# A change to a kernel

A Trainium2 kernel in Tile. Each change is traced through the code before it is run; then its result is given, and at the end why.

## The inputs

From the reference program:

~~~python
D_MODEL = 1024
BATCH = 1
SEQ = 512
DEPTH = 1
HEAD_DIM = 64
N_DIFF_HEADS = D_MODEL // 256
DIFF_WIDTH = N_DIFF_HEADS * 2 * HEAD_DIM
N_NAT_HEADS = D_MODEL // 128
NAT_WIDTH = N_NAT_HEADS * HEAD_DIM
MIX_WIDTH = DIFF_WIDTH + NAT_WIDTH
GRID_W = 64
NAT_KH_MAX = 8
NAT_KW = 16
Q_BLOCK = 128
N_EXPERTS = 32
TOP_K = 4
D_FF_EXPERT = D_MODEL
SWIGLU_LIMIT = 7.0
SWIGLU_ALPHA = 1.702
MOE_BLOCK = 128
RMS_EPS = 1e-6
kernel_name = "hybrid_diffattn_natten_moe_encoder"
_drawn_inputs = setup_inputs
def setup_inputs(seed: int = 0) -> dict:
    key = jax.random.key(seed)
    ks = jax.random.split(key, 24)
    f32 = jnp.float32
    D, F = D_MODEL, D_FF_EXPERT
    n = lambda k, shape, s: jax.random.normal(k, shape, f32) * s
    return {
        "x": n(ks[0], (BATCH, SEQ, D), 1.0),
        "c": n(ks[1], (BATCH, D), 1.0),
        "w_ada": n(ks[2], (DEPTH, D, 6 * D), 0.5 * D ** -0.5),
        "b_ada": n(ks[3], (DEPTH, 6 * D), 0.02),
        "g_pre_mix": 1.0 + n(ks[4], (DEPTH, D), 0.02),
        "g_post_mix": 1.0 + n(ks[5], (DEPTH, D), 0.02),
        "w_in": n(ks[6], (DEPTH, D, 3 * MIX_WIDTH), D ** -0.5),
        "w_out": n(ks[7], (DEPTH, MIX_WIDTH, D), MIX_WIDTH ** -0.5),
        "lam_q1": n(ks[8], (DEPTH, HEAD_DIM), 0.1),
        "lam_k1": n(ks[9], (DEPTH, HEAD_DIM), 0.1),
        "lam_q2": n(ks[10], (DEPTH, HEAD_DIM), 0.1),
        "lam_k2": n(ks[11], (DEPTH, HEAD_DIM), 0.1),
        "g_subln": 1.0 + n(ks[12], (DEPTH, 2 * HEAD_DIM), 0.02),
        "nat_rpb": n(ks[13], (DEPTH, N_NAT_HEADS, 2 * NAT_KH_MAX - 1, 2 * NAT_KW - 1), 0.02),
        "g_pre_ffn": 1.0 + n(ks[14], (DEPTH, D), 0.02),
        "g_post_ffn": 1.0 + n(ks[15], (DEPTH, D), 0.02),
        "w_router": n(ks[16], (DEPTH, D, N_EXPERTS), D ** -0.5),
        "b_router": n(ks[17], (DEPTH, N_EXPERTS), 0.01),
        "w1": n(ks[18], (DEPTH, N_EXPERTS, D, 2 * F), D ** -0.5),
        "b1": n(ks[19], (DEPTH, N_EXPERTS, 2 * F), 0.01),
        "w2": n(ks[20], (DEPTH, N_EXPERTS, F, D), F ** -0.5),
        "b2": n(ks[21], (DEPTH, N_EXPERTS, D), 0.01),
    }
def setup_inputs(seed=0):
    import zlib
    import numpy as np
    out = dict(_drawn_inputs(seed))
    spreads = {}
    factors = {'g_pre_mix': 4.667,
     'g_post_mix': 4.234,
     'lam_k1': 6.26,
     'lam_q2': 6.278,
     'g_subln': 3.871,
     'nat_rpb': 8.0,
     'g_post_ffn': 8.0,
     'b_router': 3.171,
     'b1': 8.0,
     'b2': 8.0}
    for name, (base, spread) in spreads.items():
        noise = np.random.default_rng([zlib.crc32(name.encode()), seed]).standard_normal(out[name].shape)
        drawn = base * np.exp(spread * noise) if base else spread * noise
        out[name] = __import__('jax').numpy.asarray(drawn.astype(out[name].dtype))
    for name, factor in factors.items():
        out[name] = (out[name] * factor).astype(out[name].dtype)
    return out
~~~

## The kernel

This version passes the check below. Parts that the changes do not touch are left out, as marked.

~~~python
import math
from contextlib import ExitStack
import concourse.bass as bass
import concourse.tile as tile
from concourse import mybir
from concourse._compat import with_exitstack
from concourse.masks import make_identity
F32 = mybir.dt.float32
F32R = mybir.dt.float32r
BF16 = mybir.dt.bfloat16
I32 = mybir.dt.int32
U32 = mybir.dt.uint32
AF = mybir.ActivationFunctionType
ALU = mybir.AluOpType
AX = mybir.AxisListType
PSUM = bass.MemoryType.PSUM
DRAM = bass.MemoryType.DRAM
P = 128
D = 1024
L = 512
KT = D // P
NT = L // P
NE = 32
TOPK = 4
EPS = 1e-6
NEG = -1.0e30
# ... lines 27 to 33 stand in the diff
PAIRS = (11, 22)
RANKS = [r for r in range(NE) if r not in (2, 3)]
for n, p in enumerate(PAIRS):
    RANKS.insert(p, 2 + n)
# ... lines 38 to 42 left out
LOOP_AT = 2
LEAD = 3
@with_exitstack
def encoder_layer(ctx: ExitStack, tc: tile.TileContext, x, c, w_ada, b_ada, g_pre_mix, g_post_mix,
# ... lines 47 to 49 left out
    ENG = mybir.EngineType
    xr = x[0].rearrange("(r i c) d -> i r c d", r=8, i=4)
    outr = out[0].rearrange("(r i c) d -> i r c d", r=8, i=4)
    cp = ctx.enter_context(tc.tile_pool(name="cp", bufs=1))
    rawa = ctx.enter_context(tc.tile_pool(name="rawa", bufs=RING_A))
    drp = ctx.enter_context(tc.tile_pool(name="drp", bufs=1, space=DRAM))
# ... lines 56 to 81 left out
    def rstd(pool, st):
        for _ in rstd_steps(pool, st):
            pass
    adaw = w_ada[0].rearrange("(k p) n -> p k n", p=P)
    winv = w_in[0].rearrange("(k p) n -> p k n", p=P)
    rings = [rawa]
    class Feed:
        def __init__(self):
# ... lines 90 to 96 stand in the diff
            self.n += 1
            w = rings[ring].tile([P, 2048], F32, tag="raw%d" % int(ring), name="raw")
            o = 0
            for src in srcs:
                src = src() if callable(src) else src
                n = 1
                for d in src.shape[1:]:
                    n *= d
                if len(src.shape) == 3 and src.shape[0] == 8:
                    n = D
# ... lines 107 to 113 stand in the diff
            got, w = self.ready.pop(0)
            assert got == name, (got, name)
            return w
    feed = Feed()
# ... lines 118 to 149 left out
    ident = cp.tile([P, P], F32, name="ident")
    make_identity(nc, ident)
    mod_d = drp.tile([4, 4 * D], F32, name="mod_d")
    mod_r = drp.tile([4 * D], F32, name="mod_r")
    x1 = cp.tile([P, NT, D], F32, name="x1")
    mixT = x1.rearrange("p t (k q) -> p k t q", k=KT)
    tri = cp.tile([P, P], BF16, name="tri")
    allone = cp.tile([P, P], BF16, name="allone")
# ... lines 158 to 163 left out
    def iota(dst, pattern, base=0, rows=0):
        nc.gpsimd.iota(dst, pattern=pattern, base=base, channel_multiplier=rows, allow_small_or_imprecise_dtypes=True)
    slotno = cp.tile([P, 2, P], BF16, name="slotno")
# ... lines 167 to 173 left out
    iota(eval_, [[0, P]], rows=1)
    trash = cp.tile([P, 1], F32, name="trash")
    iota(trash, [[0, 1]], base=L, rows=1)
    emask = cp.tile([P, NE], F32, name="emask")
    group = cp.tile([P, 1], F32, name="group")
    rowe = cp.tile([P, 2], F32, name="rowe")
# ... lines 180 to 182 left out
        rs = slice(r * NE, (r + 1) * NE)
# ... lines 184 to 186 left out
    right = ctx.enter_context(ExitStack())
    wo = []
    with ExitStack() as m:
# ... lines 190 to 194 left out
        m.enter_context(tc.manual_schedule(engines={ENG.PE, ENG.SP}))
        st = m.enter_context(tc.tile_pool(name="st", bufs=1))
        rows = st.tile([4 * KT, P], F32, name="rows")
# ... lines 198 to 202 left out
        for _ in range(RING_A):
# ... lines 204 to 229 left out
            rs = st.tile([P, NT], F32, name="rs")
# ... lines 231 to 243 left out
                    tp = pp.tile([P, 4, P], F32, tag="T", name="tp")
# ... lines 245 to 279 left out
        nc.gpsimd.iota(pi, pattern=[[0, 1]], base=0, channel_multiplier=1)
# ... lines 281 to 352 left out
            wh = pj.tile([P, KT, 256], F32R, tag="wh", name="wh")
            wl = pj.tile([P, KT, 256], F32R, tag="wl", name="wl")
# ... lines 355 to 375 left out
            ps = pp.tile([P, NT, P], F32, tag="T", name="ps")
# ... lines 377 to 477 left out
                tp = pp.tile([P, 4, P], F32, tag="T", name="tp")
# ... lines 479 to 528 left out
                    tp = pp.tile([P, 4, P], F32, tag="T", name="tp")
# ... lines 530 to 548 left out
        def prepare_out():
            right.close()
            wop = right.enter_context(tc.tile_pool(name="wop", bufs=1, side="right", reuse_waits="tile"))
# ... lines 552 to 555 left out
            for q in range(4):
                wo.append((wop.tile([P, 2, D], F32R, name="wh%d" % q), wop.tile([P, 2, D], F32R, name="wl%d" % q)))
                w = feed.take("wo").rearrange("p (k n) -> p k n", k=2)
                for j in range(2):
                    split(wo[q][0][:, j, :], wo[q][1][:, j, :], w[:, j, :])
                    if j == 0:
                        yield
# ... lines 563 to 569 stand in the diff
        b = stream()
        later = prepare_out()
        pieces = [(Diff if i < 16 else Nat)(i // 4, i % 4) for i in range(32)]
        tiles = 0
# ... lines 574 to 588 left out
        subs = [subln(h) for h in range(4)]
        for i in range(32 + 3):
# ... lines 591 to 600 left out
            for half in range(2):
                n = int(owed / (2 - half))
                project(n if i < 28 else 1)
                owed -= n
                if half == 0 and 0 <= i - 2 < 32:
# ... lines 606 to 615 stand in the diff
            subs.pop(0)
        for _ in later:
            pass
    xp = ctx.enter_context(tc.tile_pool(name="xp", bufs=1, reuse_waits="tile"))
    gf = xp.tile([P, D], F32, name="gf")
    packed = xp.tile([P, NT, 4, NE], BF16, name="packed")
    h2_d = drp.tile([L, D], F32, name="h2_d")
    f_d = drp.tile([L + P, D], F32, name="f_d")
    gx = [xp.tile([P, D], F32, name="gx%d" % i) for i in range(2)]
# ... lines 625 to 684 stand in the diff
                mh = mo.tile([P, 4, P], F32R, name="mh")
# ... lines 686 to 730 stand in the diff
                for j in range(4):
# ... lines 732 to 779 stand in the diff
            while u + n < NE and RANKS[u + n] == RANKS[u] + n and HEIGHTS[u + n] == HEIGHTS[u]:
                n += 1
# ... lines 782 to 812 stand in the diff
        e3 = m.enter_context(tc.tile_pool(name="e3", bufs=4, reuse_waits="tile"))
        pa = m.enter_context(tc.tile_pool(name="pa", bufs=6, space=PSUM, reuse_waits="tile"))
        pt = m.enter_context(tc.tile_pool(name="pt", bufs=2, space=PSUM, reuse_waits="tile"))
        def positions(pos, chosen, cols):
            n = cols.stop - cols.start
            ps = pt.tile([P, 512], F32, tag="tp", name="ps")
            pv = ps[:, :NT * n].rearrange("p (t e) -> p t e", t=NT)
            for t in range(NT):
                for u in range(t):
                    nc.tensor.matmul(pv[:, t, :], allone, chosen[:, u, 0, cols], start=(u == 0), stop=False)
                nc.tensor.matmul(pv[:, t, :], tri, chosen[:, t, 0, cols], start=(t == 0), stop=True)
            nc.vector.scalar_tensor_tensor(out=pos, in0=pv, scalar=1.0, in1=chosen[:, :, 0, cols], op0=ALU.add, op1=ALU.mult)
            nc.vector.tensor_scalar(pos, pos, -1.0, None, ALU.add)
        def counts(chosen, name):
            ps = pt.tile([P, 512], F32, tag="tp", name="ps")
            for u in range(NT):
                nc.tensor.matmul(ps[:, :NE], allone, chosen[:, u, 0, :], start=(u == 0), stop=(u == NT - 1))
            cnt = e1.tile([P, NE], F32, name=name)
            nc.vector.tensor_copy(cnt, ps[:, :NE])
# ... lines 832 to 853 stand in the diff
            col = e1.tile([P, 1], F32, name="col")
            nc.vector.scalar_tensor_tensor(out=cnt, in0=cnt, scalar=float(NE), in1=erow, op0=ALU.mult, op1=ALU.subtract)
            for e in range(STATIC):
                nc.vector.memset(cnt[:, e:e + 1], float((STATIC - e) << 20))
            nc.vector.scalar_tensor_tensor(out=tmp, in0=cnt, scalar=1.0, in1=emask, op0=ALU.mult, op1=ALU.mult, accum_out=col)
            more = e1.tile([P, NE], BF16, name="more")
            nc.vector.tensor_scalar(more, cnt, col, None, ALU.is_lt)
            yield
            ps = pt.tile([P, 512], F32, tag="tp", name="ps")
            nc.tensor.matmul(ps[:, :NE], allone[:NE, :], more[:NE, :], start=True, stop=True)
            nc.vector.scalar_tensor_tensor(out=tmp, in0=ps[:, :NE], scalar=1.0, in1=emask, op0=ALU.mult, op1=ALU.mult,
                                           accum_out=col)
# ... lines 866 to 870 left out
            ps = pt.tile([P, 512], F32, tag="tp", name="ps")
# ... lines 872 to 877 left out
            ps = pt.tile([P, 512], F32, tag="tp", name="ps")
            for t in range(NT):
                nc.tensor.matmul(ps[:, t * P:(t + 1) * P], pk[:, t, :], move, start=True, stop=True)
            nc.scalar.activation(aux.rearrange("p t j e -> p (t j e)"), ps, AF.Copy)
            ps = pt.tile([P, 512], F32, tag="tp", name="ps")
            nc.tensor.matmul(ps[:, :NE], eval_, move[:NE, :NE], start=True, stop=True)
            nc.vector.tensor_copy(permf, ps[:, :NE])
            nc.vector.tensor_copy(perm_i, permf)
            yield
# ... lines 887 to 893 stand in the diff
            yield
            nblk = e1.tile([P, NE], F32, name="nblk")
            nc.vector.tensor_tensor(out=cnt, in0=cnt, in1=held, op=ALU.subtract)
            nc.vector.tensor_scalar(nblk, cnt, 0.0, None, ALU.is_gt)
            for lim in (128.0, 256.0, 384.0):
                nc.vector.tensor_scalar(tmp, cnt, lim, None, ALU.is_gt)
# ... lines 900 to 923 stand in the diff
            def slots(self):
                self.oh = e2.tile([P, NT, P], BF16, name="oh")
# ... lines 926 to 944 stand in the diff
                for t in range(NT):
                    nc.tensor.matmul(ps[:h, :3], self.oh[:, t, :h], self.gates(t), start=(t == 0), stop=(t == NT - 1))
                ls = e2.tile([P, 3], F32, name="ld")[:h]
                nc.scalar.activation(ls, ps[:h, :3], AF.Copy)
                self.gt = e3.tile([P, 1], F32, name="gt")[:h]
                nc.gpsimd.tensor_scalar(self.gt, ls[:, 0:1], ls[:, 1:2], ls[:, 2:3], ALU.add, ALU.add)
            def xt(self, q):
                if q == 0:
                    self.xh = e2.tile([P, KT, P], F32R, name="xh")[:, :, :self.h]
                    self.xl = e2.tile([P, KT, P], F32R, name="xl")[:, :, :self.h]
                    self.gh, self.gl, self.hp, self.yp = {}, {}, {}, {}
                tp = pt.tile([P, 4, P], F32, tag="tp", name="tp")[:, :, :self.h]
                for j in range(4):
                    k = q * 4 + j
                    nc.tensor.transpose(tp[:, j, :], self.gx[:, k * P:(k + 1) * P], ident[:self.h, :self.h])
                split(self.xh[:, q * 4:q * 4 + 4, :], self.xl[:, q * 4:q * 4 + 4, :], tp)
# ... lines 961 to 971 left out
                tp = pt.tile([P, 2, P], F32, tag="tp", name="tp")[:, :, :h]
# ... lines 973 to 984 left out
        class Unit:
            def __init__(self, blocks, ecol):
                self.blocks, self.ecol = blocks, ecol
            def rows(self):
                self.sl = e2.tile([P, 2], F32R, name="sl")
                nc.vector.tensor_scalar(self.sl, rowe, self.ecol, None, ALU.is_equal)
            def product(self, down, n, k0, wh, wl):
                for b in self.blocks:
                    acc = b.yp if down else b.hp
                    if k0 == 0:
                        acc[n] = pa.tile([P, 512], F32, tag="acc", name="acc")[:b.h]
                        i = 4 + n if down else n
                        one = bass.AP(self.sl.tensor, self.sl.offset + i // 3, [self.sl.ap[0], [0, b.h]])
                        nc.tensor.matmul(acc[n], one, bias[:, i % 3 * 512:(i % 3 + 1) * 512], start=True,
                                         stop=False)
                for part in range(2):
                    for b in self.blocks:
                        acc = (b.yp if down else b.hp)[n]
                        for j in range(wh.shape[1]):
# ... lines 1004 to 1006 left out
                            if part == 0:
                                nc.tensor.matmul(acc, xh, wh[:, j, :], start=False, stop=False)
                                nc.tensor.matmul(acc, xl, wh[:, j, :], start=False, stop=False)
# ... lines 1010 to 1036 stand in the diff
                if u != "f" and c == 0 and u >= STATIC:
                    expert[u] = nc.sync.value_load(perm_i[0:1, u:u + 1], min_val=0, max_val=NE - 1)
                feed.load()
        def unit(u, pos, table):
            col = u if u < NE else 0
            n = len(line)
            un[u] = Unit([Block(pos[:, :, u], lambda t: table[:, t, 1:4, u], b, h, gx[(n + b) % 2])
                          for b, h in enumerate(HEIGHTS[u])],
                         (erow if u < STATIC else permf)[:, u:u + 1])
            line.extend(un[u].blocks)
            return un[u]
        def at(u):
# ... lines 1049 to 1078 left out
        tables = order()
        def run_unit(u):
            cur, old = un[u], un.get(u - 1)
            todo = at(u)
            for s in range(24):
                i = u * 24 + s
                if u + s > 0:
                    next(tables, None)
                if s == 0 and old:
                    finish(old.blocks[0])
                prepare_hi(i + LEAD)
                now = todo.pop(s, [])
                for f, a in now:
                    if f.__name__ == "glu_a":
                        f(*a)
                prepare_lo(i + LEAD)
                for f, a in now:
                    if f.__name__ == "glu_b":
                        f(*a)
                down, n, h = chunks[s // 2]
                cur.product(down, n, h * 4 + s % 2 * 2, *parts.pop(i))
                if s % 2 == 1:
                    load()
                for f, a in now:
                    if f.__name__ not in ("glu_a", "glu_b"):
                        f(*a)
            late.update({s - 24: fs for s, fs in todo.items()})
        ohT, yparts = [], []
        def turn_slots(b):
            ps = pt.tile([P, NT, P], F32, tag="tp", name="ps")[:b.h]
# ... lines 1109 to 1133 left out
                    sums.append(e2.tile([P, 2, 2], F32, name="st"))
# ... lines 1135 to 1163 left out
            run(adds[:2])
            run(z3)
            run(factor(1, adds[2:]))
        def finish(b):
# ... lines 1168 to 1191 stand in the diff
            ucol = e1.tile([P, 1], F32, name="ucol")
            bcol = e1.tile([P, 1], F32, name="bcol")
            ecol = e1.tile([P, 1], F32, name="ecol")
            nc.vector.tensor_copy(ucol, over_u[:, bass.ds(v, 1)])
            nc.vector.tensor_copy(bcol, over_b[:, bass.ds(v, 1)])
            pick = e1.tile([P, NE], F32, name="pick")
# ... lines 1198 to 1202 left out
            nc.vector.scalar_tensor_tensor(out=pw[:, 0, :], in0=permf, scalar=1.0, in1=pick, op0=ALU.mult, op1=ALU.mult,
                                           accum_out=ecol)
# ... lines 1205 to 1245 left out
def kernel(**inputs):
# ... lines 1247 to 1253 left out
    for name in _INS:
        a = _np.ascontiguousarray(inputs[name])
        arrays[f"in_{name}_dram"] = a
        args.append(nc.dram_tensor(f"in_{name}_dram", a.shape, _mybir.dt.from_np(a.dtype), kind="ExternalInput").ap())
# ... lines 1258 to 1264 left out
~~~

## The check

Each version is built for the chip and then run in the instruction-level simulator with its race detector on. The run must end, and the outputs must be finite and agree with the reference within bounds. A version can fail by a data race, a semaphore race, a deadlock, NaN or inf, wrong values, a read of memory that it has not written, or a refusal by the build. The simulator fills memory that was never written with NaN and refuses most reads of bytes that still belong to an earlier tile. Tile gives a tile its slot at its first write; tiles of one tag take their slots in the order in which the code first writes them, while other ready work may be reordered; a deadlock over slots is found when the kernel is built.

## Change 1, to the kernel above

~~~diff
--- before.py
+++ after.py
@@ -27,7 +27,6 @@
 LIMIT = 7.0
 LIMIT_GLU = LIMIT / (1.0 + math.exp(-1.702 * LIMIT))
 LAM_INIT = 0.2
-MAXOVER = 32
 RING_A = 4
 RING_B = 6
 STATIC = 2
@@ -90,7 +89,7 @@
             self.items, self.ready, self.n = [], [], 0
         def add(self, name, *srcs, ring=0):
             self.items.append((name, srcs, ring))
-        def load(self):
+        def load(self, eng=nc.sync):
             if self.n == len(self.items):
                 return
             name, srcs, ring = self.items[self.n]
@@ -107,7 +106,7 @@
                 dst = w[:, o:o + n]
                 if len(src.shape) == 3 and src.shape[0] == P:
                     dst = dst.rearrange("p (k n) -> p k n", k=src.shape[1])
-                nc.sync.dma_start(dst, src)
+                eng.dma_start(dst, src)
                 o += n
             self.ready.append((name, w))
         def take(self, name):
@@ -563,7 +562,7 @@
                     else:
                         feed.load()
                         yield
-                if q == 0:
+                if q == 3:
                     for r in range(4):
                         nc.vector.tensor_add(mb, mb, msum[:, r, :])
                     nc.gpsimd.dma_start(mod_r.rearrange("(p j) -> p j", p=P), mb)
@@ -606,10 +605,9 @@
                     pieces[i - 2].turn()
             if 0 <= i - 3 < 32:
                 pieces[i - 3].value()
-            if i >= 19:
-                for _ in range(3):
-                    while subs and next(subs[0], None) is None:
-                        subs.pop(0)
+            for _ in range(2):
+                if subs and i >= 4 * (4 - len(subs)) + 7 and next(subs[0], None) is None:
+                    subs.pop(0)
         while subs:
             while next(subs[0], None) is not None:
                 pass
@@ -625,60 +623,61 @@
     bias = xp.tile([P, 1536], F32R, name="bias")
     takes = xp.tile([P, P], BF16, name="takes")
     held = xp.tile([P, NE], F32, name="held")
+    lo4 = xp.tile([P, NT, NE + TOPK], F32, name="lo4")
+    top8 = xp.tile([P, NT, 8], F32, name="top8")
+    rest = xp.tile([P, NT, NE + TOPK], F32, name="rest")
+    first = xp.tile([P, NT, STATIC], F32, name="first")
     with ExitStack() as m:
         o1 = m.enter_context(tc.tile_pool(name="o1", bufs=1, reuse_waits="tile"))
         o2 = m.enter_context(tc.tile_pool(name="o2", bufs=2, reuse_waits="tile"))
         mo = right.enter_context(tc.tile_pool(name="mo", bufs=4, side="right", reuse_waits="tile"))
         op = m.enter_context(tc.tile_pool(name="op", bufs=2, space=PSUM, reuse_waits="tile"))
-        m.enter_context(tc.manual_schedule(engines={ENG.PE, ENG.SP}))
+        order_kept = ctx.enter_context(ExitStack())
+        order_kept.enter_context(tc.manual_schedule())
+        halves = [slice(n * 512, (n + 1) * 512) for n in range(2)]
         def bcast(eng, dst, src, n=D):
             eng.dma_start(dst, bass.AP(src.tensor, src.offset, [[0, P], [1, n]]))
         gp = o1.tile([P, D], F32, name="gp")
         a2 = o1.tile([P, D], F32, name="a2")
         s2 = o1.tile([P, D], F32, name="s2")
-        res = {}
+        gains, res = {}, {}
+        def row(dst, m, g):
+            bcast(nc.sync, dst, mod_r[m * D:(m + 1) * D])
+            if g is not None:
+                gains[m] = gx[1] if m == 0 else o1.tile([P, D], F32, tag="gv", name="gv")
+                bcast(nc.sync, gains[m], g[0])
+        def gain(dst, m):
+            if m == 2:
+                nc.vector.scalar_tensor_tensor(out=dst, in0=dst, scalar=1.0, in1=gains[m], op0=ALU.add, op1=ALU.mult)
+            else:
+                nc.vector.tensor_mul(dst, dst, gains[m])
         def residual(t):
             res[t] = mo.tile([P, D], F32, name="res", bufs=2)
             nc.sync.dma_start(res[t], xr[t])
-        rows = ((gp, g_post_mix), (a2, g_pre_ffn), (s2, None), (gf, g_post_ffn))
-        def row(n, gv=None):
-            dst, g = rows[n]
-            m = (0, 2, 1, 3)[n]
-            bcast(nc.gpsimd, dst, mod_r[m * D:(m + 1) * D])
-            if g is not None:
-                gv = o1.tile([P, D], F32, tag="gv", name="gv")
-                bcast(nc.gpsimd, gv, g[0])
-                if n == 1:
-                    nc.vector.scalar_tensor_tensor(out=dst, in0=dst, scalar=1.0, in1=gv, op0=ALU.add, op1=ALU.mult)
-                else:
-                    nc.vector.tensor_mul(dst, dst, gv)
         wr = o1.tile([P, KT, NE], F32, name="wr")
         br = o1.tile([P, NE], F32, name="br")
-        lo4 = o1.tile([P, NT, NE + TOPK], F32, name="lo4")
-        nc.gpsimd.memset(lo4, 3.0e38)
-        def bias_table():
-            for n in range(2):
-                bt = o1.tile([P, 768], F32, name="bt")
-                for r in range(2):
-                    lo, hi = slice(r * NE, (r + 1) * NE), slice((2 + r) * NE, (3 + r) * NE)
-                    nc.sync.dma_start(bt[lo], b1[0, :, n * 768:(n + 1) * 768])
-                    if n == 0:
-                        nc.sync.dma_start(bt[hi, :512], b1[0, :, 1536:2048])
-                        nc.sync.dma_start(bt[hi, 512:], b2[0, :, 0:256])
-                    else:
-                        nc.sync.dma_start(bt[hi], b2[0, :, 256:1024])
-                for rs, w in ((slice(0, 2 * NE), 768), (slice(2 * NE, P), 512 * (1 - n))):
-                    odd = bt[rs, :w].rearrange("p (f two) -> p f two", two=2)[:, :, 1]
-                    if w:
-                        nc.vector.tensor_scalar(odd, odd, 1.0, None, ALU.add)
-                bs = bias[:, n * 768:(n + 1) * 768]
-                nc.scalar.activation(bs, bt, AF.Copy)
-                for r in (1, 3):
-                    rs = slice(r * NE, (r + 1) * NE)
-                    nc.vector.tensor_tensor(out=bs[rs], in0=bt[rs], in1=bs[rs].bitcast(F32), op=ALU.subtract)
-                yield
-        us, r2s = {}, {}
-        ops, mixes = {}, {}
+        def bias_load(n):
+            bt = tables[n] = gf[:, :768] if n else o1.tile([P, 768], F32, name="bt")
+            for r in range(2):
+                lo, hi = slice(r * NE, (r + 1) * NE), slice((2 + r) * NE, (3 + r) * NE)
+                nc.sync.dma_start(bt[lo], b1[0, :, n * 768:(n + 1) * 768])
+                if n == 0:
+                    nc.sync.dma_start(bt[hi, :512], b1[0, :, 1536:2048])
+                    nc.sync.dma_start(bt[hi, 512:], b2[0, :, 0:256])
+                else:
+                    nc.sync.dma_start(bt[hi], b2[0, :, 256:1024])
+        def bias_table(n):
+            bt = tables[n]
+            for rs, w in ((slice(0, 2 * NE), 768), (slice(2 * NE, P), 512 * (1 - n))):
+                odd = bt[rs, :w].rearrange("p (f two) -> p f two", two=2)[:, :, 1]
+                if w:
+                    nc.vector.tensor_scalar(odd, odd, 1.0, None, ALU.add)
+            bs = bias[:, n * 768:(n + 1) * 768]
+            nc.scalar.activation(bs, bt, AF.Copy)
+            for r in (1, 3):
+                rs = slice(r * NE, (r + 1) * NE)
+                nc.vector.tensor_tensor(out=bs[rs], in0=bt[rs], in1=bs[rs].bitcast(F32), op=ALU.subtract)
+        tables, ops, mixes, us, sts, lgs, los = {}, {}, {}, {}, {}, {}, {}
         def operands(t):
             ops[t] = []
             for q in range(2):
@@ -686,45 +685,48 @@
                 ml = mo.tile([P, 4, P], F32R, name="ml")
                 split(mh, ml, mixT[:, 4 * q:4 * q + 4, t])
                 ops[t].append((mh, ml))
-        def project_out(t):
-            mhl = ops.pop(t)
-            mix = mixes[t] = op.tile([P, D], F32, tag="mix", name="mix")
-            for n in range(2):
-                ns = slice(n * 512, (n + 1) * 512)
-                for k in range(KT):
-                    wh, wl = wo[k // 2]
-                    mh, ml = mhl[k // 4]
-                    nc.tensor.matmul(mix[:, ns], mh[:, k % 4, :], wh[:, k % 2, ns], start=(k == 0), stop=False)
-                    nc.tensor.matmul(mix[:, ns], ml[:, k % 4, :], wh[:, k % 2, ns], start=False, stop=False)
-                    nc.tensor.matmul(mix[:, ns], mh[:, k % 4, :], wl[:, k % 2, ns], start=False, stop=(k == KT - 1))
+        def project_out(t, n=None, ks=range(KT)):
+            if n is None:
+                for n in range(2):
+                    project_out(t, n)
+                return
+            mhl = ops[t]
+            ns = halves[n]
+            if ks[0] == 0:
+                mixes.setdefault(t, []).append(op.tile([P, 512], F32, tag="mix", name="mix", bufs=4))
+            mix = mixes[t][n]
+            for k in ks:
+                wh, wl = wo[k // 2]
+                mh, ml = mhl[k // 4]
+                nc.tensor.matmul(mix, mh[:, k % 4, :], wh[:, k % 2, ns], start=(k == 0), stop=False)
+                nc.tensor.matmul(mix, ml[:, k % 4, :], wh[:, k % 2, ns], start=False, stop=False)
+                nc.tensor.matmul(mix, mh[:, k % 4, :], wl[:, k % 2, ns], start=False, stop=(k == KT - 1))
+        def gated(t):
+            st = sts[t] = o2.tile([P, 4], F32, name="st", bufs=4)
+            u = us[t] = o2.tile([P, D], F32, name="u", bufs=4)
+            for n, ns in enumerate(halves):
+                mix = mixes[t][n]
+                nc.scalar.activation(u[:, ns], mix, AF.Square, accum_out=st[:, n:n + 1])
+                nc.vector.tensor_tensor(out=x1[:, t, ns], in0=mix, in1=gp[:, ns], op=ALU.mult)
+            rstd(o2, st[:, 0:2])
         def residual_in(t):
-            mix = mixes.pop(t)
-            st = o2.tile([P, 4], F32, name="st")
-            sq = o1.tile([P, 512], F32, name="sq")
-            for n in range(2):
-                ns = slice(n * 512, (n + 1) * 512)
-                nc.scalar.activation(sq, mix[:, ns], AF.Square, accum_out=st[:, n:n + 1])
-            for n in range(2):
-                ns = slice(n * 512, (n + 1) * 512)
-                nc.vector.tensor_tensor(out=x1[:, t, ns], in0=mix[:, ns], in1=gp[:, ns], op=ALU.mult)
-            rstd(o2, st[:, 0:2])
-            u = o2.tile([P, D], F32, name="u", bufs=3)
-            for n in range(2):
-                ns = slice(n * 512, (n + 1) * 512)
+            st = sts[t]
+            u = us[t]
+            for n, ns in enumerate(halves):
                 nc.vector.scalar_tensor_tensor(out=x1[:, t, ns], in0=x1[:, t, ns], scalar=st[:, 0:1], in1=res[t][:, ns],
                                                op0=ALU.mult, op1=ALU.add)
-                nc.scalar.activation(sq, x1[:, t, ns], AF.Square, accum_out=st[:, 2 + n:3 + n])
                 nc.vector.tensor_mul(u[:, ns], x1[:, t, ns], a2[:, ns])
-            us[t] = u
-            r2s[t] = st[:, 2:4]
+                nc.scalar.activation(res[t][:, ns], x1[:, t, ns], AF.Square, accum_out=st[:, 2 + n:3 + n])
+        def norm(t):
+            rstd(o2, sts[t][:, 2:4])
         def write_h2(t):
-            rstd(o2, r2s[t])
-            r2s[t] = r2s[t][:, 0:1]
-            h2 = us[t]
-            nc.vector.scalar_tensor_tensor(out=h2, in0=us[t], scalar=r2s[t], in1=s2, op0=ALU.mult, op1=ALU.add)
-            nc.gpsimd.dma_start(h2_d[t * P:(t + 1) * P, :], h2)
+            r2 = sts[t][:, 2:3]
+            nc.vector.scalar_tensor_tensor(out=us[t], in0=us[t], scalar=r2, in1=s2, op0=ALU.mult, op1=ALU.add)
+            nc.gpsimd.dma_start(h2_d[t * P:(t + 1) * P, :], us[t])
         def router(src):
-            lg = op.tile([P, NE], F32, tag="lg", name="lg")
+            lg = op.tile([P, 512], F32, tag="lg", name="lg")
+            lgT, lg = lg[:NE, :P], lg[:, P:P + NE]
+            hTs = []
             for q in range(2):
                 tp = op.tile([P, 4, P], F32, tag="T", name="tp")
                 hT = o2.tile([P, 4, P], F32, name="hT")
@@ -732,48 +734,60 @@
                     k = q * 4 + j
                     nc.tensor.transpose(tp[:, j, :], src[:, k * P:(k + 1) * P], ident)
                 nc.scalar.activation(hT, tp, AF.Copy)
-                for j in range(4):
-                    k = q * 4 + j
-                    nc.tensor.matmul(lg, hT[:, j, :], wr[:, k, :], start=(k == 0), stop=(k == KT - 1))
+                hTs.append(hT)
+            for k in range(KT):
+                nc.tensor.matmul(lgT, wr[:, k, :], hTs[k // 4][:, k % 4, :], start=(k == 0), stop=(k == KT - 1))
+            ls = o2.tile([NE, P], F32, name="ls")
+            nc.scalar.activation(ls, lgT, AF.Copy)
+            nc.tensor.transpose(lg, ls, ident[:NE, :NE])
             return lg
         def route(t):
-            lg = router(us[t])
-            write_h2(t)
             lo = lo4[:, t, :NE]
-            nc.vector.scalar_tensor_tensor(out=lo, in0=lg, scalar=r2s[t], in1=br, op0=ALU.mult, op1=ALU.add)
-            m8 = o2.tile([P, 8], F32, name="m8")
-            nc.vector.max(m8, lo4[:, t, :])
-            rest = o2.tile([P, NE + TOPK], F32, name="rest")
-            nc.vector.match_replace(rest, m8, lo4[:, t, :], -3.0e38)
-            nc.vector.tensor_tensor(out=packed[:, t, 0, :], in0=rest[:, :NE], in1=lo, op=ALU.is_lt)
-            los[t] = (lo, m8, rest[:, :NE])
-        los = {}
-        def gates(t):
-            lo, m8, gt = los[t]
-            nm = o2.tile([P, 1], F32, name="nm")
-            nc.vector.tensor_scalar_mul(nm, m8[:, TOPK:TOPK + 1], -1.0)
-            nc.scalar.activation(lo, lo, AF.Exp, bias=nm)
-            gsum = o2.tile([P, 1], F32, name="gsum")
-            nc.vector.scalar_tensor_tensor(out=lo, in0=lo, scalar=1.0, in1=packed[:, t, 0, :], op0=ALU.mult, op1=ALU.mult,
-                                           accum_out=gsum)
-            nc.vector.reciprocal(gsum, gsum)
-            nc.vector.tensor_scalar_mul(lo, lo, gsum)
-            nc.vector.tensor_copy(packed[:, t, 1, :], lo)
-            nc.vector.tensor_tensor(out=gt, in0=lo, in1=packed[:, t, 1, :], op=ALU.subtract)
-            nc.vector.tensor_copy(packed[:, t, 2, :], gt)
-            nc.vector.tensor_tensor(out=packed[:, t, 3, :], in0=gt, in1=packed[:, t, 2, :], op=ALU.subtract)
-        row(0)
-        row(1)
-        row(2)
+            nc.vector.scalar_tensor_tensor(out=lo, in0=lgs.pop(t), scalar=sts[t][:, 2:3], in1=br, op0=ALU.mult, op1=ALU.add)
+            nc.vector.max(top8[:, t, :], lo4[:, t, :])
+            nc.vector.match_replace(rest[:, t, :], top8[:, t, :], lo4[:, t, :], -3.0e38)
+            nc.vector.tensor_tensor(out=packed[:, t, 0, :], in0=rest[:, t, :NE], in1=lo, op=ALU.is_lt)
+        def place(t):
+            ps = op.tile([P, 4, P], F32, tag="T", name="ps")[:, 0, :STATIC]
+            for u in range(t + 1):
+                nc.tensor.matmul(ps, tri if u == t else allone, packed[:, u, 0, :STATIC], start=(u == 0), stop=(u == t))
+            at = first[:, t, :]
+            nc.vector.scalar_tensor_tensor(out=at, in0=ps, scalar=1.0, in1=packed[:, t, 0, :STATIC], op0=ALU.add, op1=ALU.mult)
+            nc.vector.tensor_scalar(at, at, -1.0, None, ALU.add)
+            nc.vector.tensor_scalar(oh0[:, t, :], slotno[:, 0, :], at[:, 0:1], None, ALU.is_equal)
+        def first_rows(t):
+            for x, ns in zip(x0, halves):
+                nc.tensor.matmul(x, oh0[:, t, :], us[t][:, ns], start=(t == 0), stop=(t == NT - 1))
+        parts, raws = {}, {}
+        half_chunks = [(u, s) for u in range(NE) for s in range(24)]
+        def prepare_hi(i):
+            if i >= len(half_chunks):
+                return
+            u, s = half_chunks[i]
+            if s % 2 == 0:
+                raws[0] = feed.take((u, s // 2)).rearrange("p (k n) -> p k n", k=4)
+            w = raws[0][:, s % 2 * 2:s % 2 * 2 + 2, :]
+            wh = wp.tile([P, 2, 512], F32R, tag="wh", name="wh")
+            nc.scalar.activation(wh, w, AF.Copy)
+            parts[i] = (w, wh)
+        def prepare_lo(i):
+            if i >= len(half_chunks):
+                return
+            w, wh = parts[i]
+            wl = wp.tile([P, 2, 512], F32R, tag="wl", name="wl")
+            nc.vector.tensor_tensor(out=wl, in0=w, in1=wh.bitcast(F32), op=ALU.subtract)
+            parts[i] = (wh, wl)
+        row(gp, 0, g_post_mix)
         residual(0)
+        row(a2, 2, g_pre_ffn)
         residual(1)
         nc.sync.dma_start(wr, w_router[0].rearrange("(k p) e -> p k e", p=P))
         bcast(nc.sync, br, b_router[0], NE)
-        operands(0)
-        project_out(0)
-        operands(1)
-        for g in gx:
-            nc.gpsimd.memset(g, 0.0)
+        row(s2, 1, None)
+        bias_load(0)
+        bias_load(1)
+        nc.gpsimd.memset(lo4, 3.0e38)
+        nc.gpsimd.memset(gx[0], 0.0)
         u = 0
         while u < NE:
             n = 1
@@ -782,31 +796,73 @@
             iota(takes.rearrange("p (j u) -> p j u", j=4)[:, :, u:u + n], [[NE, 4], [1, n]], base=RANKS[u])
             nc.gpsimd.memset(held[:, u:u + n], float(sum(HEIGHTS[u])))
             u += n
-        table = bias_table()
-        for t in range(NT):
-            if t + 1 < NT:
-                project_out(t + 1)
-            if t + 1 == NT - 1:
-                right.close()
-                wp = ctx.enter_context(tc.tile_pool(name="wp", bufs=LEAD + 1, side="right", reuse_waits="tile"))
-                rings.append(ctx.enter_context(tc.tile_pool(name="rawb", bufs=RING_B, side="right", reuse_waits="tile")))
-                for _ in range(RING_B):
-                    feed.load()
-            residual_in(t)
-            if t + 2 < NT:
-                operands(t + 2)
-                residual(t + 2)
-            if t == 0:
-                nc.vector.tensor_add(br, br, router(s2))
-            if t == NT - 1:
-                row(3)
-                for q in range(NT + 1):
-                    nc.gpsimd.dma_start(f_d[q * P:(q + 1) * P, :], gx[0])
-            route(t)
-            if t < NT - 1:
-                gates(t)
-                next(table, None)
-        gates(NT - 1)
+        operands(0)
+        project_out(0)
+        operands(1)
+        project_out(1)
+        gain(gp, 0)
+        gain(a2, 2)
+        gated(0)
+        residual_in(0)
+        norm(0)
+        operands(2)
+        residual(2)
+        gated(1)
+        lgs[0] = router(us[0])
+        project_out(2)
+        residual_in(1)
+        norm(1)
+        write_h2(0)
+        operands(3)
+        bias_table(0)
+        residual(3)
+        bias_table(1)
+        oh0 = o1.tile([P, 768], F32, tag="bt", name="oh0")[:, :NT * P].rearrange("p (t q) -> p t q", t=NT)
+        row(gf, 3, g_post_ffn)
+        for q in range(NT + 1):
+            nc.gpsimd.dma_start(f_d[q * P:(q + 1) * P, :], gx[0])
+        gated(2)
+        nc.vector.tensor_add(br, br, router(s2))
+        route(0)
+        lgs[1] = router(us[1])
+        place(0)
+        project_out(3, 0)
+        residual_in(2)
+        norm(2)
+        route(1)
+        write_h2(1)
+        gain(gf, 3)
+        lgs[2] = router(us[2])
+        project_out(3, 1, range(5))
+        write_h2(2)
+        route(2)
+        place(1)
+        place(2)
+        project_out(3, 1, range(5, KT))
+        right.close()
+        wp = ctx.enter_context(tc.tile_pool(name="wp", bufs=LEAD + 1, side="right", reuse_waits="tile"))
+        rings.append(ctx.enter_context(tc.tile_pool(name="rawb", bufs=RING_B, side="right", reuse_waits="tile")))
+        for _ in range(RING_B - 2):
+            feed.load()
+        gated(3)
+        x0 = [op.tile([P, 512], F32, tag="mix", name="x0", bufs=4) for _ in halves]
+        first_rows(0)
+        first_rows(1)
+        first_rows(2)
+        residual_in(3)
+        norm(3)
+        lgs[3] = router(us[3])
+        write_h2(3)
+        for _ in range(2):
+            feed.load(nc.gpsimd)
+        route(3)
+        place(3)
+        first_rows(3)
+        for i in range(LEAD):
+            prepare_hi(i)
+            prepare_lo(i)
+        for x, ns in zip(x0, halves):
+            nc.scalar.activation(gx[0][:, ns], x, AF.Copy)
     with ExitStack() as m:
         e1 = m.enter_context(tc.tile_pool(name="e1", bufs=1, reuse_waits="tile"))
         e2 = m.enter_context(tc.tile_pool(name="e2", bufs=2, reuse_waits="tile"))
@@ -832,22 +888,42 @@
             return cnt
         zero = e1.tile([P, NE], F32, name="zero")
         nc.gpsimd.memset(zero, 0.0)
+        one = e1.tile([P, NE], F32, name="one")
+        nc.gpsimd.memset(one, 1.0)
         def prefix(out, src):
             nc.vector.tensor_tensor_scan(out, src, zero, 0.0, ALU.add, ALU.add)
         permf = e1.tile([P, NE], F32, name="permf")
         perm_i = e1.tile([P, NE], I32, name="perm_i")
         aux = e1.tile([P, NT, 4, NE], BF16, name="aux")
         pos = e1.tile([P, NT, NE], F32, name="pos")
-        over_u = e1.tile([P, MAXOVER], F32, name="over_u")
-        over_b = e1.tile([P, MAXOVER], F32, name="over_b")
-        over_i = e1.tile([P, MAXOVER + 1], I32, name="over_i")
+        over_u = e1.tile([P, NE], F32, name="over_u")
+        over_b = e1.tile([P, NE], F32, name="over_b")
+        over_i = e1.tile([P, NE + 1], I32, name="over_i")
+        def gates():
+            nm = e2.tile([P, NT], F32, name="nm")
+            gsum = e2.tile([P, NT], F32, name="gsum")
+            lo, g, gt = lo4[:, :, :NE], packed[:, :, 1, :], rest[:, :, :NE]
+            nc.vector.tensor_scalar_mul(nm, top8[:, :, TOPK], -1.0)
+            for t in range(NT):
+                nc.scalar.activation(lo4[:, t, :NE], lo4[:, t, :NE], AF.Exp, bias=nm[:, t:t + 1])
+                nc.vector.scalar_tensor_tensor(out=lo4[:, t, :NE], in0=lo4[:, t, :NE], scalar=1.0, in1=packed[:, t, 0, :],
+                                               op0=ALU.mult, op1=ALU.mult, accum_out=gsum[:, t:t + 1])
+            nc.vector.reciprocal(gsum, gsum)
+            for t in range(NT):
+                nc.vector.tensor_scalar_mul(lo4[:, t, :NE], lo4[:, t, :NE], gsum[:, t:t + 1])
+            nc.vector.tensor_copy(g, lo)
+            nc.vector.tensor_tensor(out=gt, in0=lo, in1=g, op=ALU.subtract)
+            nc.vector.tensor_copy(packed[:, :, 2, :], gt)
+            nc.vector.tensor_tensor(out=packed[:, :, 3, :], in0=gt, in1=packed[:, :, 2, :], op=ALU.subtract)
         def order():
             line[1].slots()
             yield
             line[1].gather()
             cnt = counts(packed, "cnt")
             yield
-            line[0].gate()
+            gates()
+            yield
+            yield
             line[1].gate()
             rank = e1.tile([P, NE], F32, name="rank")
             tmp = e1.tile([P, NE], F32, name="ptmp")
@@ -887,7 +963,7 @@
             yield
             positions(pos, aux, slice(0, NE))
             yield
-            for f in (line[2].slots, line[2].gather, line[2].gate):
+            for f in (line[2].slots, line[2].gather, line[2].gate, line[0].slots, line[0].index, line[0].gate):
                 yield
                 f()
             cnt = counts(aux, "cntu")
@@ -900,24 +976,26 @@
                 nc.vector.tensor_add(nblk, nblk, tmp)
             yield
             prefix(rank, nblk)
-            uno = e1.tile([P, MAXOVER], F32, name="uno")
-            iota(uno, [[1, MAXOVER]])
-            unob = bass.AP(uno.tensor, uno.offset, [uno.ap[0], uno.ap[1], [0, NE]])
-            endb = bass.AP(rank.tensor, rank.offset, [rank.ap[0], [0, MAXOVER], rank.ap[-1]])
-            nblb = bass.AP(nblk.tensor, nblk.offset, [nblk.ap[0], [0, MAXOVER], nblk.ap[-1]])
-            before = e1.tile([P, MAXOVER, NE], F32, tag="y", name="before")
-            nc.vector.tensor_tensor(out=before, in0=endb, in1=unob, op=ALU.is_le)
-            nc.vector.tensor_reduce(over_u, before, AX.X, ALU.add)
-            yield
-            nc.vector.tensor_scalar(over_u, over_u, NE - 1.0, None, ALU.min)
-            nc.vector.tensor_mul(before, before, nblb)
-            nc.vector.tensor_reduce(over_b, before, AX.X, ALU.add)
-            yield
-            nc.vector.tensor_tensor(out=over_b, in0=uno, in1=over_b, op=ALU.subtract)
-            nc.vector.tensor_scalar(over_b, over_b, 128.0, None, ALU.mult)
-            yield
-            nc.vector.tensor_copy(over_i[:, :MAXOVER], over_u)
-            nc.vector.tensor_copy(over_i[:, MAXOVER:], rank[:, NE - 1:NE])
+            at = e1.tile([NE, 2], F32, name="at")
+            vth = rowe[:NE, 0:1]
+            before = e1.tile([NE, NE], F32, name="before")
+            nc.vector.scalar_tensor_tensor(out=before, in0=rank[:NE], scalar=vth, in1=one[:NE], op0=ALU.is_le, op1=ALU.mult,
+                                           accum_out=at[:, 0:1])
+            nc.vector.scalar_tensor_tensor(out=before, in0=before, scalar=1.0, in1=nblk[:NE], op0=ALU.mult, op1=ALU.mult,
+                                           accum_out=at[:, 1:2])
+            yield
+            nc.vector.tensor_scalar(at[:, 0:1], at[:, 0:1], NE - 1.0, None, ALU.min)
+            nc.vector.tensor_scalar(at[:, 1:2], at[:, 1:2], vth, -128.0, ALU.subtract, ALU.mult)
+            over = e1.tile([NE, 2, NE], BF16, name="over")
+            for j in range(2):
+                nc.vector.tensor_scalar(over[:, j, :], emask[:NE], at[:, j:j + 1], None, ALU.mult)
+            yield
+            ps = pt.tile([P, 512], F32, tag="tp", name="ps")
+            nc.tensor.matmul(ps[:, :2 * NE], allone[:NE, :], over.rearrange("p j v -> p (j v)"), start=True, stop=True)
+            nc.vector.tensor_copy(over_u, ps[:, :NE])
+            nc.vector.tensor_copy(over_b, ps[:, NE:2 * NE])
+            nc.vector.tensor_copy(over_i[:, :NE], over_u)
+            nc.vector.tensor_copy(over_i[:, NE:], rank[:, NE - 1:NE])
         class Block:
             def __init__(self, posu, gates, slot, h, gx):
                 self.posu, self.gates, self.slot, self.h, self.gx = posu, gates, slot, h, gx[:h]
@@ -926,19 +1004,21 @@
                 for t in range(NT):
                     nc.vector.tensor_scalar(self.oh[:, t, :self.h], slotno[:, self.slot, :self.h], self.posu[:, t:t + 1], None,
                                             ALU.is_equal)
-            def gather(self):
+            def index(self):
                 h = self.h
                 ps = pt.tile([P, 512], F32, tag="tp", name="ps")
                 for j in range(2):
                     for t in range(NT):
                         nc.tensor.matmul(ps[:h, :1], self.oh[:, t, :h], auxc[:, t, j:j + 1], start=(j + t == 0),
                                          stop=(j == 1 and t == NT - 1))
-                ri = e2.tile([P, 1], I32, name="ri")[:h]
+                ri = self.ri = e2.tile([P, 1], I32, name="ri")[:h]
                 nc.vector.tensor_scalar(ri, ps[:h, :1], 4096.0, None, ALU.add)
-                nc.gpsimd.indirect_dma_start(self.gx, None, h2_d, bass.IndirectOffsetOnAxis(ap=ri.bitcast(U32), axis=0),
-                                             bounds_check=L - 1, oob_is_err=False)
                 self.yi = e3.tile([P, 1], I32, name="yi")[:h]
                 nc.gpsimd.tensor_scalar(self.yi, ri, trash[:h], None, ALU.min)
+            def gather(self):
+                self.index()
+                nc.gpsimd.indirect_dma_start(self.gx, None, h2_d, bass.IndirectOffsetOnAxis(ap=self.ri.bitcast(U32), axis=0),
+                                             bounds_check=L - 1, oob_is_err=False)
             def gate(self):
                 h = self.h
                 ps = pt.tile([P, 512], F32, tag="tp", name="ps")
@@ -1010,27 +1090,7 @@
                             else:
                                 nc.tensor.matmul(acc, xh, wl[:, j, :], start=False, stop=(k == KT - 1))
         un = {}
-        parts = {}
-        raws = {}
         line, late = [], {}
-        pieces = [(u, s) for u in range(NE) for s in range(24)]
-        def prepare_hi(i):
-            if i >= len(pieces):
-                return
-            u, s = pieces[i]
-            if s % 2 == 0:
-                raws[0] = feed.take((u, s // 2)).rearrange("p (k n) -> p k n", k=4)
-            w = raws[0][:, s % 2 * 2:s % 2 * 2 + 2, :]
-            wh = wp.tile([P, 2, 512], F32R, tag="wh", name="wh")
-            nc.scalar.activation(wh, w, AF.Copy)
-            parts[i] = (w, wh)
-        def prepare_lo(i):
-            if i >= len(pieces):
-                return
-            w, wh = parts[i]
-            wl = wp.tile([P, 2, 512], F32R, tag="wl", name="wl")
-            nc.vector.tensor_tensor(out=wl, in0=w, in1=wh.bitcast(F32), op=ALU.subtract)
-            parts[i] = (wh, wl)
         def load():
             if feed.n < len(feed.items):
                 u, c = feed.items[feed.n][0]
@@ -1168,24 +1228,17 @@
             for n in sorted(b.yp):
                 b.evac(n)
             b.scatter()
-        with tc.manual_schedule():
-            first = e1.tile([P, NT, STATIC], F32, name="first")
-            positions(first, packed, slice(0, STATIC))
-            for u in range(NE):
-                unit(u, *((first, packed) if u < STATIC else (pos, aux)))
-            line[0].slots()
-            line[0].gather()
-            for i in range(LEAD):
-                prepare_hi(i)
-                prepare_lo(i)
-            un[0].rows()
-            for q in range(2):
-                un[0].blocks[0].xt(q)
-            for u in range(LOOP_AT):
-                run_unit(u)
-            finish(un[LOOP_AT - 1].blocks[0])
-            un.pop(LOOP_AT - 1)
-        n_over = nc.values_load(over_i[0:1, MAXOVER:], min_val=0, max_val=MAXOVER - 1)
+        for u in range(NE):
+            unit(u, *((first, packed) if u < STATIC else (pos, aux)))
+        un[0].rows()
+        for q in range(2):
+            un[0].blocks[0].xt(q)
+        for u in range(LOOP_AT):
+            run_unit(u)
+        finish(un[LOOP_AT - 1].blocks[0])
+        un.pop(LOOP_AT - 1)
+        order_kept.close()
+        n_over = nc.values_load(over_i[0:1, NE:], min_val=0, max_val=NE - 1)
         with tc.For_i(0, n_over, 1) as v:
             place = nc.sync.value_load(over_i[0:1, bass.ds(v, 1)], min_val=0, max_val=NE - 1)
             er = nc.sync.value_load(perm_i[0:1, bass.ds(place, 1)], min_val=0, max_val=NE - 1)
~~~

### Trace

1. Hunks in order.
- `MAXOVER` goes; `NE` (also 32) replaces it.
- `Feed.load` takes `eng`.
- The `mb`/`mod_r` block moves from `q == 0` to `q == 3`.
- `subs` advances two steps per trip, gated by `i`.
- `xp` gains `lo4`, `top8`, `rest`, `first`; scheduling becomes `tc.manual_schedule()` for every engine, held in `order_kept`.
- `gx[1]` and `gf[:, :768]` serve as staging; `mix` becomes one-bank tiles, `bufs=4`; the router gives transposed logits first; `place` and `first_rows` replace the gather of block 0; `prepare_*` move up.
- `gates` becomes one batch inside `order()`; block 0's slots, index and gate move later.
- The overflow table is computed on 32 partitions and spread by a matmul.
- `gather` splits into `index` and `gather`.

2. `mod_r`. The generator is drained by `for _ in later: pass`, so the `q == 3` body runs before `row(gp, 0, ...)` reads `mod_r`. The read is now an SP DMA after a Pool DMA; `mod_r` is a DRAM pool tile, so Tile orders them. Where `mb` and `msum` are declared is left out.

3. Sublayer norms. Could `subln(0)` run before its pieces? With four left the gate is `i >= 7`; piece 3 gets `value()` at `i = 6`. For h=3 the gate is `i >= 19`, and piece 15 is done at 18. The gate is one trip late every time, and the following `while subs` drains the rest. The body of `subln` is left out.

4. PSUM of `op`: `mix` 4 × 1 bank, `T` 2, `lg` 2 × one bank (512 fp32). Eight, which is what exists. Slots of `mix`: t=0 takes 0,1; t=1 takes 2,3; t=2 takes 0,1 after `gated(0)`; `project_out(3, 0)` takes 2 and `(3, 1, range(5))` takes 3, after `gated(1)`; `x0` takes 0,1 after `gated(2)`. Each reuse follows its last reader in program order. `range(5, KT)` has `ks[0] == 5`, so no new tile and no `start`; the matmuls between the two parts go to other banks, so no zero region of the open group is cleared.

5. `lg` slots: `router(us[0])` 0, `router(s2)` 1, `lgs[1]` 1 after the `br` add, `lgs[2]` 0 after `route(0)`, `lgs[3]` 1 after `route(1)`. No wait points forward. Inside one bank, `lgT` is [32,128], then `ls` is copied by ScalarE, then the transpose writes columns 128 to 159. The transpose reads `ls`, so it cannot meet the ScalarE read; the Trainium skill's PSUM page makes such a meeting an error, and the data dependency excludes it. Shapes: `wr[:, k, :]` 128×32 against `hT` 128×128 gives 32×128; transposing with `ident[:NE, :NE]` gives 128×32.

6. `u` in place. `router(us[t])` must see the unscaled rows. For t=0 the router precedes `write_h2(0)`; t=1 and t=2 likewise; t=3 has `lgs[3] = router(us[3])` and then `write_h2(3)`. `first_rows(0..2)` come after `write_h2(2)`, and `first_rows(3)` after `write_h2(3)`, so they use scaled rows. `u` has four buffers, so all four stay alive. `gated` dumps squares into `u`, and `residual_in` overwrites both halves.

7. `place(t)` sums `allone` for earlier tiles and `tri` for its own, then adds 1, masks and subtracts 1: the formula of `positions`. An unchosen token gets -1, matching no slot; `oh0` is fp32 like `us[t]`. `oh0` shares tag `bt`, first written in `place(0)` after `bias_table(0)`. `x0` covers 128 rows of each half and both are copied to `gx[0]`, so empty slots are zero.

8. `gx[1]` is no longer zeroed; does a skipped gather row show unwritten bytes? `gains[m] = gx[1] if m == 0` and `bcast` fills 128×1024 with `g_post_mix`. Stale rows are finite, their one-hot sum gives gate 0, and `yi` sends them to the trash rows. Its read in `gain(gp, 0)` precedes `line[1].gather`.

9. `gf` as staging: `bias_load(1)` fills all 128 partitions of 768 columns, `bias_table(1)` reads, then `row(gf, 3, ...)` overwrites and `gain(gf, 3)` follows. The second `gv` waits for `gain(a2, 2)`, which is earlier. `tables` is rebound to `order()` only after both bias tables are done.

10. Right side after `right.close()`. `residual_in(3)` still uses `res[3]`, a tile of `mo`. Can a load land on it? By tile sizes, `wop` holds 64 KiB and `mo` 24; `wp` takes 32 and `rawb` 48, so two of six raw slots can overlap `mo`. A release depends on all accessors, so such a load waits for `residual_in(3)`. Does that lock? `residual_in(3)` needs `x1`, `st`, `a2`, `u` and `res[3]`, whose SP DMA was issued earlier; nothing up to `write_h2(3)` waits for a later SP instruction. The last two loads sit on Pool behind `write_h2(3)`. No cycle appears, even if the overlapped slots were the first ones.

11. `order()` counts. Calls start at s=1: slots 1, gather 2, gates 3, empty 4, `line[1].gate` 5. Without the left-out lines, `line[0].gate` is in call 15. `finish(old.blocks[0])` comes after call 24, leaving nine calls for hidden yields in eleven lines. Whether `at(0)` touches `gt` earlier is left out. `gates` precedes `line[1].gate` and the build of `aux`; `counts(packed)` needs only plane 0. `oh` has two buffers: line 1, line 2, then line 0 takes line 1's, already read by its gather and gate.

12. Gate arithmetic: `top8[:, t, 4]` is the greatest logit after four pads of 3.0e38, as before; `rest` is fully written by `match_replace`, then reused for residues.

13. Overflow table. On partition v: `at0` counts `rank <= v`, and `at1 = (sum - v) * -128`. Trip v=0 gives 0 blocks before; a middle v within a unit gives 0 to 384; beyond the total at most 31·128 = 3968, five significant bits, exact in bf16. `at0` is capped at 31, also exact. With `emask` diagonal, `allone[:NE]` spreads column v to all partitions; two [128,32] slices are copied. The filling lines of `rowe` and `emask` are left out; `Unit.rows` and the `accum_out=col` use imply an expert index and a diagonal. Operands start at partition 0, so the quadrant hazard of the VectorE page does not arise.

14. Space: `u` adds 4 KiB, `ls` 1, `xp` 1.3; `sq`, the old `lo4` and small tiles leave about 3. The net rise is near 3 KiB, and the total cannot be formed because parts of `cp` are left out.

15. Weighing. No fault was met. The riskiest access is `res[3]` after `right.close()`, with loads already queued for that side; it is covered because the release waits on all accessors and `residual_in(3)` needs nothing behind those loads. Next come the late `line[0].gate` and the space rise, which rest partly on unseen lines. If one of them breaks, a build refusal or a slot deadlock is likeliest. The forecast is a pass.

Verdict before the run: it passes the check (chance of passing: 76 in 100).

### Result

The version passed the check.

## Why change 1 passed

A near version deadlocked:

~~~text
DeadlockException: Deadlock detected!
Tile raw_3815 (needed by I-3816, InstDMACopy from kernel.py::110) is waiting for a slot of tag 'raw0' of pool 'rawa' (bufs=4); all of that tag's slots are held by raw_2825, raw_2876, raw_2927, raw_2959.
Tile st_3408 (needed by I-3410, InstActivation from kernel.py::703) is waiting for a slot of tag 'st' (without tag= or offset=, a tile's tag is its name) of pool 'o2' (bufs=2); all of that tag's slots are held by st_3223, st_3274.
If the tiles on a line above must be live at the same time, raise bufs= for their tag or give some of them another tag.
  line 1299, in kernel: with _tile.TileContext(nc) as tc:
~~~

From that version to this one (the hunks that bear on the fault; 13 others are left out):

~~~diff
--- before.py
+++ after.py
@@ -686,21 +686,27 @@
                 split(mh, ml, mixT[:, 4 * q:4 * q + 4, t])
                 ops[t].append((mh, ml))
-        def project_out(t):
-            mhl = ops.pop(t)
-            mix = mixes[t] = op.tile([P, D], F32, tag="mix", name="mix")
-            for ns in halves:
-                for k in range(KT):
-                    wh, wl = wo[k // 2]
-                    mh, ml = mhl[k // 4]
-                    nc.tensor.matmul(mix[:, ns], mh[:, k % 4, :], wh[:, k % 2, ns], start=(k == 0), stop=False)
-                    nc.tensor.matmul(mix[:, ns], ml[:, k % 4, :], wh[:, k % 2, ns], start=False, stop=False)
-                    nc.tensor.matmul(mix[:, ns], mh[:, k % 4, :], wl[:, k % 2, ns], start=False, stop=(k == KT - 1))
+        def project_out(t, n=None, ks=range(KT)):
+            if n is None:
+                for n in range(2):
+                    project_out(t, n)
+                return
+            mhl = ops[t]
+            ns = halves[n]
+            if ks[0] == 0:
+                mixes.setdefault(t, []).append(op.tile([P, 512], F32, tag="mix", name="mix", bufs=4))
+            mix = mixes[t][n]
+            for k in ks:
+                wh, wl = wo[k // 2]
+                mh, ml = mhl[k // 4]
+                nc.tensor.matmul(mix, mh[:, k % 4, :], wh[:, k % 2, ns], start=(k == 0), stop=False)
+                nc.tensor.matmul(mix, ml[:, k % 4, :], wh[:, k % 2, ns], start=False, stop=False)
+                nc.tensor.matmul(mix, mh[:, k % 4, :], wl[:, k % 2, ns], start=False, stop=(k == KT - 1))
         def gated(t):
-            mix = mixes.pop(t)
-            st = sts[t] = o2.tile([P, 4], F32, name="st")
+            st = sts[t] = o2.tile([P, 4], F32, name="st", bufs=4)
             u = us[t] = o2.tile([P, D], F32, name="u", bufs=4)
             for n, ns in enumerate(halves):
-                nc.scalar.activation(u[:, ns], mix[:, ns], AF.Square, accum_out=st[:, n:n + 1])
-                nc.vector.tensor_tensor(out=x1[:, t, ns], in0=mix[:, ns], in1=gp[:, ns], op=ALU.mult)
+                mix = mixes[t][n]
+                nc.scalar.activation(u[:, ns], mix, AF.Square, accum_out=st[:, n:n + 1])
+                nc.vector.tensor_tensor(out=x1[:, t, ns], in0=mix, in1=gp[:, ns], op=ALU.mult)
             rstd(o2, st[:, 0:2])
         def residual_in(t):
~~~

The place most easily broken is the lifetime of `st`. `gated(t)` makes the tile, but `route(t)` still reads `sts[t][:, 2:3]` as its scalar. In the printed order `gated(2)` comes before `route(0)`, so three `st` tiles are live there. The line that keeps it right is `st = sts[t] = o2.tile([P, 4], F32, name="st", bufs=4)`: four tiles for t = 0 to 3, none reused.

The near version had the same line without `bufs=4`, in a pool of two. Its message says `st_3408`, needed by the activation I-3410, waits while `st_3223` and `st_3274` hold both slots. These are likely the tiles of t = 2, 0 and 1. If the near version's calls, which are not printed, stand in the order printed above, the Square of `gated(2)` must wait for `route(0)` to release the first. Under `tc.manual_schedule()` `route(0)` reads the `br` that `router(s2)` feeds, and the ScalarE copies of that router stand behind that Square. That would close the cycle.

The `raw0` line is likely a consequence: its slots are freed by the `prepare_*` calls, queued behind the stuck work. The rule comes from the message: a tile waits while all slots of its tag are held. The build found it, so nothing reached a chip.

The trace in hindsight. The recounts agree: eight PSUM banks, `line[0].gate` in call 15 with nine calls left when the left-out lines are not counted, two raw slots over `mo`, 3968 at most in the overflow table.

No step decided the case. Steps 4, 5, 6 and 9 count the slots of `mix`, `lg`, `u` and `gv`, but the `st` tag, where the near version locked, is not counted; step 6 stops at `u`. The pass was therefore forecast without closing its nearest risk.

Steps 2, 3, 11, 13 and 14 rested partly on left-out lines, and step 10 partly on an assumed placement of the raw slots. The result settles, for the build and simulator, the doubts over the late `line[0].gate`, the space and the loads after `right.close()`.

To carry over. When a change puts every engine in written order and delays a reader past later allocations, count for each tag, small statistics tiles included, how many tiles still await a read at each new first write, and compare with `bufs`.
